# Two transformer layers mixing attention, a state-space scan and a Fourier transform

A Trainium2 kernel in raw Bass, and a series of changes to it. Each change is traced through the code, then its result is given.

PE, ACT, DVE and Pool each run their own instruction stream, ordered by semaphores that `Signal` wraps: `mark` stores the running count under a key, and `at` returns the count recorded for a key, or 1 for a key that was never marked. SBUF tensors are placed by hand with `rest`, so many share bytes, and `ps` is four PSUM slots of two 512-column banks each. In each layer PE forms the scan output from `cout`, `snat`, `toep` and `us`, multiplies by `wglu` for the gated unit, whose gate ACT writes to `sig`, then runs attention over four head pairs `h2`. For a pair it makes q, k and v from the weights in `pws`, then walks the units `(j, b)`. Each unit goes through scores in `ps[:, u % 2]`, the maximum on DVE, the exponential on ACT, normalisation on DVE, transposes on PE and a copy into `pt` on ACT; the product with `vv` gathers in `ps[:, 3]`.

## The inputs

The reference program's inputs, by name, type and shape:

~~~text
x: float32 [1, 512, 1024]
c: float32 [1, 1024]
ctx: float32 [1, 256, 1024]
c_ctx: float32 [1024]
ada_w: float32 [2, 1024, 6144]
ada_b: float32 [2, 6144]
ln1: float32 [2, 1024]
ln2: float32 [2, 1024]
w_in: float32 [2, 1024, 1440]
q_norm: float32 [2, 384]
w_uq: float32 [2, 384, 768]
kv_norm: float32 [2, 256]
w_ukv: float32 [2, 256, 1024]
ssm_a_re: float32 [2, 2, 24, 64]
ssm_a_im: float32 [2, 2, 24, 64]
ssm_log_step: float32 [2, 2, 24]
ssm_b_re: float32 [2, 2, 24, 64, 16]
ssm_b_im: float32 [2, 2, 24, 64, 16]
ssm_c_re: float32 [2, 2, 24, 16, 64]
ssm_c_im: float32 [2, 2, 24, 16, 64]
ssm_d: float32 [2, 384]
w_glu: float32 [2, 384, 384]
b_glu: float32 [2, 384]
w_br_attn: float32 [2, 512, 1024]
w_br_fourier: float32 [2, 384, 1024]
w_br_ssm: float32 [2, 384, 1024]
w_gate: float32 [2, 1024, 3072]
b_gate: float32 [2, 3072]
w_out: float32 [2, 1024, 1024]
w_mlp1: float32 [2, 1024, 4096]
w_mlp2: float32 [2, 4096, 1024]
final_norm: float32 [1024]
~~~

## The kernel

This version passes the check below. Parts that the changes do not touch are left out, as marked.

~~~python
from contextlib import ExitStack
import numpy as np
import concourse.bass as bass
from concourse import mybir
F32 = mybir.dt.float32
F32R = mybir.dt.float32r
ALU = mybir.AluOpType
ACT = mybir.ActivationFunctionType
AXX = mybir.AxisListType.X
P = 128
D = 1024
KD = D // P
LAT, CTX = 512, 256
TOK = LAT + CTX
DEPTH = 2
HEADS = 8
NOPE, ROPE, VH = 64, 32, 64
QL, KVL = 384, 256
KQ, KKV = QL // P, KVL // P
SCALE = 1.0 / float(np.sqrt(NOPE + ROPE))
GROUPS, GP, NS = 24, 16, 64
CH = 8
NC = TOK // CH
NCL, NCC = LAT // CH, CTX // CH
SCAN_SPLIT = 5
EPS = 1e-6
N_IN, N_MERGE, N_OUT, QUARTERS = 12, 40, 8, 4
N_TILES = N_IN + N_MERGE + N_OUT + QUARTERS * 16
RAW_SLOTS, W_SLOTS = 2, 4
ADA_TILES = 48
ADA_PAIRS = ADA_TILES // 8
ADA_AT = ((0, 3, 4, 6), (6, 8, 9, 10))
class Signal:
    def __init__(self, sem, book):
        self.sem, self.book, self.new = sem, book, {}
        self.n, self.body, self.turns = 0, None, 1
    def mark(self, key, by=1):
        self.n += by
        self.new[key] = (self.n, self.body)
        return by
    def at(self, key, turn=0):
        n, body = self.book.get(key, (1, None))
        if body is not None:
            n = turn * self.book["loop", body] + n
        return n
    def start_loop(self, name):
        self.body, self.first = name, self.n
    def end_loop(self, turns):
        k = self.n - self.first
        self.new["loop", self.body] = k
        self.n += (turns - 1) * k
        self.body = None
def build(nc, A, out, book):
    ctx = ExitStack()
    with ctx:
        BASE = 16512
        CONST, RING = BASE, BASE + 8192
        HREG = RING + (RAW_SLOTS + 2 * W_SLOTS) * KD * P * 4
        REST = HREG + 2 * KD * TOK * 4
        def at(name, off, shape, dt=F32):
            return nc.alloc_sbuf_tensor_at(name, shape, dt, offset=off)
        place = [CONST]
        def const(name, shape):
            t = at(name, place[0], shape)
            n = 4
            for s in shape[1:]:
                n *= s
            place[0] += -(-n // 32) * 32
            assert place[0] <= RING
            return t
# ... lines 71 to 98 left out
        def rest(name, off, shape, dt=F32):
            return at(name, REST + off, shape, dt)
        zq = rest("zq", 0, [P, KQ, TOK])
        zkv = rest("zkv", 9216, [P, KKV, TOK])
        kk = rest("kk", 15360, [P, 2, TOK])
        zf = rest("zf", 21504, [P, 3, TOK])
        of = rest("of", 21504, [P, 3, TOK])
        zs = rest("zs", 30720, [P, 3, CH, NC])
        us = rest("us", 39936, [P, GROUPS, NC])
        osm = rest("osm", 39936, [P, 3, TOK])
        snat = rest("snat", 49152, [P, 2, GROUPS, NC])
        yp = rest("yp", 49152, [P, 3, TOK])
        yg = rest("yg", 58368, [P, 3, TOK])
        ss = rest("ss", 67584, [P, NC + 1, 2, GROUPS])
        bint = rest("bint", 89088, [P, GROUPS, 2, P])
        cout = rest("cout", 89088, [P, 2, GROUPS, P])
        toep = rest("toep", 67584, [P, GROUPS, P])
        wglu = rest("wglu", 79872, [P, 3, 3 * P])
        sig = rest("sig", 84480, [P, TOK])
        pq = rest("pq", 49152, [P, TOK // P, 3, 2 * P])
        dft_l = rest("dft_l", 89088, [P, LAT // P, 2, LAT])
        dft_c = rest("dft_c", 105472, [P, CTX // P, 2, CTX])
        c64 = rest("c64", 109568, [P, 2 * P])
        qq = rest("qq", 49152, [P, 2, TOK])
        vv = rest("vv", 55296, [P, TOK // P, P])
        pr = rest("pr", 58368, [P, 3, TOK])
        pt = rest("pt", 67584, [P, TOK // P, LAT])
        pws = (rest("pw0", 30720, [P, 1280]), rest("pw1", 79872, [P, 1280]))
        rt = rest("rt", 84992, [P, TOK])
        oah = rest("oah", 89088, [P, 4, TOK], F32R)
        oal = rest("oal", 89088 + 12288, [P, 4, TOK], F32R)
        m_sb = rest("m_sb", 0, [P, KD, TOK])
        gt = rest("gt", 24576, [P, 2, TOK])
        acc = rest("acc", 30720, [P, TOK])
        tmp = rest("tmp", 33792, [P, TOK])
        osh = rest("osh", 49152, [P, 3, TOK], F32R)
        osl = rest("osl", 58368, [P, 3, TOK], F32R)
        ofh = rest("ofh", 67584, [P, 3, TOK], F32R)
        ofl = rest("ofl", 76800, [P, 3, TOK], F32R)
        x = rest("x", 49152, [P, KD, TOK])
# ... lines 139 to 165 left out
        ps = ctx.enter_context(nc.psum_tensor("ps", [P, 4, 1024], F32))
        def dram(name, shape):
            return nc.dram_tensor(name, shape, F32, kind="Internal").ap()
# ... lines 169 to 175 left out
        def signal(name):
            signals.append(Signal(ctx.enter_context(nc.semaphore(name)), book.setdefault(name, {})))
            signals[-1].name = name
            return signals[-1]
# ... lines 180 to 229 left out
        scan = signal("scan")
        snat_act = signal("snat_act")
        snat_dve = signal("snat_dve")
        y_done = signal("y_done")
        y_evac = signal("y_evac")
        y_stored = signal("y_stored")
        y_in = signal("y_in")
        y_skip = signal("y_skip")
        gelu = signal("gelu")
        glu_done = signal("glu_done")
        glu_sig = signal("glu_sig")
        os_ready = signal("os_ready")
        pw_in = [signal(f"pw_in{j}") for j in range(2)]
        q_done = signal("q_done")
        q_act = signal("q_act")
        k_done = signal("k_done")
        k_act = signal("k_act")
        v_done = signal("v_done")
        v_act = signal("v_act")
        sc_done = signal("sc_done")
        max_ready = signal("max_ready")
        nmax_ready = signal("nmax_ready")
        exp_ready = signal("exp_ready")
        rsum_ready = signal("rsum_ready")
        p_ready = signal("p_ready")
        pt_done = signal("pt_done")
        pt_evac = signal("pt_evac")
        pv_done = signal("pv_done")
        oh_ready = signal("oh_ready")
        ol_ready = signal("ol_ready")
# ... lines 260 to 274 left out
        def pair(p, n):
            return ps[:, p % 4, 0:n]
        def spans(n):
            return [(0, 512)] + ([(512, 768)] if n > 512 else [])
        def product(pe, p, w, kts, xh, xl, n, first, last):
            ins = None
            for i, (kw, kx) in enumerate(kts):
                for j, (ww, xx) in enumerate(((whi, xh), (whi, xl), (wlo, xh))):
                    for a, b in spans(n):
                        ins = pe.matmul(ps[:, p % 4, a:b], ww[:, w % W_SLOTS, kw * P:(kw + 1) * P],
                                        xx[:, kx, a:b], start=(first and i == 0 and j == 0),
                                        stop=(last and i == len(kts) - 1 and j == 2))
            return ins
        def wait_w(pe, t):
            pe.wait_ge(w_split.sem, 2 * (t + 1))
        def pe_rms(pe, key, n):
            for k in range(KD):
                pe.wait_ge(sq_ready.sem, sq_ready.at((key, k)))
                for a, b in spans(n):
                    ins = pe.matmul(ps[:, 3, a:b], ones[:, :], sqt[:, k % 2, a:b], start=(k == 0), stop=(k == KD - 1))
                ins.then_inc(sq_used.sem, sq_used.mark((key, k)))
# ... lines 296 to 312 left out
        def act_ada(act, first, turns):
            with act.Fori(first, first + turns) as i:
                for j in range(2):
                    act.wait_ge(ada_used[4 * j + 3].sem, i + 1)
                    if first:
                        act.wait_ge(ada_turned.sem, i * 2 + (j - 1))
                    act.copy(ada_rows[:, j, :], ps[0:2, 2, 512 * j:512 * j + 512]).then_inc(ada_row[j].sem, 1)
        def pe_layer(pe, l):
# ... lines 321 to 325 left out
            def tile(i, p):
                wait_w(pe, t0 + i)
                product(pe, p, t0 + i, full, hh, hl, TOK if i < 6 else n, True, True).then_inc(
                    w_used.sem, w_used.mark(t0 + i))
            def square_sums(q, kts, m):
                for k in range(kts):
                    pe.wait_ge(sn_sq.sem, sn_sq.at((l, q, k)))
                    for a, b in spans(m):
                        ins = pe.matmul(ps[:, 2, a:b], ones[:, :], sq_s[:, k % 2, a:b],
                                        start=(k == 0), stop=(k == kts - 1))
                    ins.then_inc(sn_used.sem, sn_used.mark((l, q, k)))
# ... lines 337 to 347 left out
            for q in range(6):
# ... lines 349 to 353 left out
                for ri in range(2):
                    for j in range(4):
                        g = 4 * q + j
                        ins = pe.matmul(ps[:, 3 - q % 2, ri * 512 + j * NC:ri * 512 + (j + 1) * NC], bint[:, g, ri, :],
                                        us[:, g, :], start=True, stop=True)
                ins.then_inc(bu_done.sem, bu_done.mark((l, q)))
            pe.wait_ge(bu_act.sem, bu_act.at((l, 5)))
# ... lines 361 to 377 left out
            for b in blocks:
                if b >= 2:
                    pe.wait_ge(fr_pq.sem, fr_pq.at((l, b - 2)))
                for i in range(3):
                    ins = pe.matmul(ps[:, 1 + b % 2, i * 256:i * 256 + 256], zf[:, i, b * P:b * P + P],
                                    c64[:, :], start=True, stop=True)
                ins.then_inc(fr_a.sem, fr_a.mark((l, b)))
            pe.wait_ge(fr_pq.sem, fr_pq.at((l, len(blocks) - 1)))
            for i in range(3):
                for (a, e), tab, b0, nb in ((spans(n)[0], dft_l, 0, 4),) + (((512, 768), dft_c, 4, 2),) * (n > 512):
                    for b in range(nb):
                        for cs in range(2):
                            ins = pe.matmul(ps[:, (3, 0, 1)[i], a:e], pq[:, b0 + b, i, cs * P:cs * P + P],
                                            tab[:, b, cs, :], start=(b == 0 and cs == 0), stop=(b == nb - 1 and cs == 1))
                ins.then_inc(fr_b.sem, fr_b.mark((l, i)))
            pe.wait_ge(fr_evac.sem, fr_evac.at((l, 2)))
            pe.wait_ge(snat_act.sem, snat_act.at(l))
            pe.wait_ge(snat_dve.sem, snat_dve.at(l))
            pe.wait_ge(cout_in.sem, cout_in.at(l))
            pe.wait_ge(toep_in.sem, toep_in.at(l))
            for g in range(GROUPS):
                q, j = divmod(g, 4)
                o = ps[:, 1 + q // 2, 512 * (q % 2) + j * NC:512 * (q % 2) + (j + 1) * NC]
                pe.matmul(o, cout[:, 0, g, :], snat[:, 0, g, :], start=True, stop=False)
                pe.matmul(o, cout[:, 1, g, :], snat[:, 1, g, :], start=False, stop=False)
                ins = pe.matmul(o, toep[:, g, :], us[:, g, :], start=False, stop=True)
                if j == 3:
                    ins.then_inc(y_done.sem, y_done.mark((l, q)))
            pe.wait_ge(gelu.sem, gelu.at(l))
            pe.wait_ge(glu_w_in.sem, glu_w_in.at(l))
            for o in range(3):
                if o == 2:
                    pe.wait_ge(glu_sig.sem, glu_sig.at((l, 0)))
                for k in range(3):
                    for a, b in spans(TOK):
                        ins = pe.matmul(ps[:, o % 2, a:b], wglu[:, k, o * P:o * P + P], yg[:, k, a:b],
                                        start=(k == 0), stop=(k == 2))
                ins.then_inc(glu_done.sem, glu_done.mark((l, o)))
            pe.wait_ge(glu_sig.sem, glu_sig.at((l, 2)))
            nq = n // P
            pe.wait_ge(sn_scale.sem, sn_scale.at((l, 0)))
            for h2 in range(4):
                pw = pws[h2 % 2]
                pe.wait_ge(pw_in[h2 % 2].sem, pw_in[h2 % 2].at((l, h2)))
                if h2:
                    pe.wait_ge(ol_ready.sem, ol_ready.at((l, h2 - 1)))
                for j in range(2):
                    for k in range(KQ):
                        for a, b in spans(n):
                            ins = pe.matmul(ps[:, j, a:b], pw[:, (j * KQ + k) * P:(j * KQ + k + 1) * P], zq[:, k, a:b],
                                            start=(k == 0), stop=(k == KQ - 1))
                    ins.then_inc(q_done.sem, q_done.mark((l, h2, j)))
                for k in range(KKV):
                    for a, b in spans(TOK):
                        ins = pe.matmul(ps[:, 2, a:b], pw[:, (6 + k) * P:(7 + k) * P], zkv[:, k, a:b],
                                        start=(k == 0), stop=(k == KKV - 1))
                ins.then_inc(k_done.sem, k_done.mark((l, h2)))
                for b in range(TOK // P):
                    for k in range(KKV):
                        ins = pe.matmul(ps[:, 3, b * P:b * P + P], zkv[:, k, b * P:b * P + P],
                                        pw[:, (8 + k) * P:(9 + k) * P], start=(k == 0), stop=(k == KKV - 1),
                                        skip_group_check=True)
                ins.then_inc(v_done.sem, v_done.mark((l, h2)))
                pe.wait_ge(ropes.sem, ropes.at(("q", l, h2, 1, 2)))
                pe.wait_ge(q_act.sem, q_act.at((l, h2, 1)))
                pe.wait_ge(k_act.sem, k_act.at((l, h2)))
                pe.wait_ge(v_act.sem, v_act.at((l, h2)))
                units = [(j, b) for j in range(2) for b in range(nq)]
                def scores(u):
                    j, b = units[u]
                    if u >= 2:
                        pe.wait_ge(exp_ready.sem, exp_ready.at((l, h2, u - 2)))
                    keys = spans(TOK) if b < 4 else [(512, 768)]
                    for a, e in keys:
                        ins = pe.matmul(ps[:, u % 2, a:e], qq[0:96, j, b * P:b * P + P], kk[0:96, j, a:e],
                                        start=True, stop=True)
                    ins.then_inc(sc_done.sem, sc_done.mark((l, h2, u)))
                def mix(u):
                    j, b = units[u]
                    pe.wait_ge(pt_evac.sem, pt_evac.at((l, h2, u)))
                    o = ps[j * VH:(j + 1) * VH, 3, 0:512] if b == 3 else ps[j * VH:(j + 1) * VH, 3, 512:768]
                    kb = range(6) if b < 4 else range(4, 6)
                    for c in kb:
                        ins = pe.matmul(o, vv[:, c, j * VH:(j + 1) * VH], pt[:, c, 0:(512 if b == 3 else 256)],
                                        start=(c == kb[0]), stop=(c == 5))
                    ins.then_inc(pv_done.sem, pv_done.mark((l, h2, j, b)))
                scores(0)
                scores(1)
                for u, (j, b) in enumerate(units):
                    if u + 2 < len(units):
                        scores(u + 2)
                    if u and units[u - 1][1] in (3, 5):
                        mix(u - 1)
                    pe.wait_ge(p_ready.sem, p_ready.at((l, h2, u)))
                    if u >= 1:
                        pe.wait_ge(pt_evac.sem, pt_evac.at((l, h2, u - 1)))
                    kb = range(6) if b < 4 else range(4, 6)
                    for c in kb:
                        ins = pe.transpose(ps[:, 2, c * P:c * P + P], pr[:, u % 3, c * P:c * P + P], ident[:, :])
                    ins.then_inc(pt_done.sem, pt_done.mark((l, h2, u)))
                mix(len(units) - 1)
            pe.wait_ge(ol_ready.sem, ol_ready.at((l, 3)))
            pe.wait_ge(ml_ready.sem, ml_ready.at(l))
            for m in range(KD):
                t = t0 + N_IN + 5 * m
                seq = 6 * m
                full = [(k, k) for k in range(KD)]
                def free(i):
                    if i < 4:
                        return
                    mm, r = divmod(i - 4, 6)
                    if r in (0, 3, 5):
                        pe.wait_ge(g_ready.sem, g_ready.at((l, mm, (0, 3, 5).index(r))))
                    else:
                        pe.wait_ge(br_dve.sem, br_dve.at((l, mm, (1, 2, 4).index(r))))
                free(seq)
                wait_w(pe, t)
                product(pe, seq, t, full, hh, hl, n, True, True).then_inc(w_used.sem, w_used.mark(t))
                free(seq + 1)
                free(seq + 2)
                wait_w(pe, t + 1)
                product(pe, seq + 1, t + 1, [(k, k) for k in range(4)], oah, oal, n, True, True).then_inc(
                    br_done.sem, br_done.mark((l, m, 0)))
                product(pe, seq + 2, t + 1, [(4, 0)], osh, osl, n, True, False).then_inc(w_used.sem, w_used.mark(t + 1))
                free(seq + 3)
                wait_w(pe, t + 2)
                product(pe, seq + 3, t + 2, full, hh, hl, n, True, True).then_inc(w_used.sem, w_used.mark(t + 2))
                free(seq + 4)
                wait_w(pe, t + 3)
                product(pe, seq + 2, t + 3, [(0, 1), (1, 2)], osh, osl, n, False, True).then_inc(
                    br_done.sem, br_done.mark((l, m, 1)))
                product(pe, seq + 4, t + 3, [(2, 0), (3, 1), (4, 2)], ofh, ofl, n, True, True).then_inc(
                    w_used.sem, w_used.mark(t + 3))
                free(seq + 5)
                wait_w(pe, t + 4)
                product(pe, seq + 5, t + 4, full, hh, hl, n, True, True).then_inc(w_used.sem, w_used.mark(t + 4))
            pe.wait_ge(m_ready.sem, m_ready.at((l, KD - 1)))
            for m in range(N_OUT):
# ... lines 516 to 519 left out
                if m >= 4:
                    pe.wait_ge(x_add.sem, x_add.at((l, m - 4)))
                product(pe, m, w, [(k, k) for k in range(KD)], hh, hl, n, True, True).then_inc(
                    w_used.sem, w_used.mark(w))
            pe.wait_ge(x_add.sem, x_add.at((l, KD - 1)))
# ... lines 525 to 528 left out
            with pe.Fori(0, QUARTERS) as i:
                for m in range(KD):
# ... lines 531 to 533 left out
                    else:
                        pe.wait_ge(x_add.sem, i * KD + (x_add.book.get((l, KD - 1), (1,))[0]))
                    product(pe, m, m, [(k, k) for k in range(KD)], hh, hl, n, True, True).then_inc(
                        w_used.sem, w_used.mark((l, "m1", m)))
                for m in range(KD):
# ... lines 539 to 541 left out
                    if m >= 4:
                        pe.wait_ge(x_add.sem, x_add.at((l, "mlp", m - 4), i))
                    product(pe, m, KD + m, [(k, k) for k in range(KD)], midh, midl, n, True, True).then_inc(
                        w_used.sem, w_used.mark((l, "m2", m)))
            w_used.end_loop(QUARTERS)
# ... lines 547 to 603 left out
            def split(t0, u, i):
                pool.wait_ge(raw_full[u % 2].sem, i * 32 + 16 * (u // 2 + 1))
                if t0:
                    pool.wait_ge(w_used.sem, i * 4 + (u - 3))
                pool.sem_inc(w_turn.sem, 1)
                pool.tensor_scalar(whi[:, u, :], raw[:, u % 2, :], 1.0, 0.0, ALU.mult, ALU.add).then_inc(w_split.sem, 1)
                pool.wait_ge(w_split.sem, i * 8 + (2 * u + 1))
                pool.tensor_tensor(wlo[:, u, :], raw[:, u % 2, :], whi[:, u, :].bitcast(F32), ALU.subtract).then_inc(
                    w_split.sem, 1)
# ... lines 613 to 618 left out
        def act_rms(act, key, n):
            for k in range(KD):
                if k >= 2:
                    act.wait_ge(sq_used.sem, sq_used.at((key, k - 2)))
                act.activation(sqt[:, k % 2, 0:n], x[:, k, 0:n], ACT.Square).then_inc(
                    sq_ready.sem, sq_ready.mark((key, k)))
            act.wait_ge(sq_used.sem, sq_used.at((key, KD - 1)))
            act.activation(rstd[:, 0:n], ps[:, 3, 0:n], ACT.Sqrt, bias=eps_col[:, 0:1],
                                              scale=1.0 / D).then_inc(rms_ready.sem, rms_ready.mark(key))
        def act_norm(act, l, w, n):
            act_rms(act, (l, w), n)
            row = 0 if w == 1 else 3
            for k in range(KD):
                act.wait_ge(nt_ready.sem, nt_ready.at((l, w, k)))
                for s, (a, b) in enumerate(spans(n)):
                    ins = act.activation(hh[:, k, a:b], nt[:, k % 2, a:b], ACT.Identity,
                                         bias=ada[:, l, row * KD + k, s:s + 1])
                ins.then_inc(hi_ready.sem, hi_ready.mark((l, w, k)))
        def act_layer(act, l):
# ... lines 638 to 644 left out
            def evacuate(i, dst, p):
                act.wait_ge(w_used.sem, w_used.at(l * N_TILES + i))
                m = TOK if i < 6 else n
                act.copy(dst[:, 0:m], pair(p, m)).then_inc(in_act.sem, in_act.mark((l, i)))
            def square(q, src, k, m):
                if k >= 2:
                    act.wait_ge(sn_used.sem, sn_used.at((l, q, k - 2)))
                act.activation(sq_s[:, k % 2, 0:m], src[:, k, 0:m], ACT.Square).then_inc(sn_sq.sem, sn_sq.mark((l, q, k)))
# ... lines 653 to 658 left out
            for s in range(CH):
                act.dma_start(us[s * GP:(s + 1) * GP, :, :], v[s]).then_inc(us_in.sem, us_in.mark((l, s), 16))
            evacuate(4, zkv[:, 1], 0)
            act.wait_ge(in_act.sem, in_act.at((l, 4)))
# ... lines 663 to 697 left out
            act.wait_ge(sn_scale.sem, sn_scale.at((l, 0)))
            act.dma_start(cout[:].rearrange("p r g s -> p (r g s)"), cout_d[l]).then_inc(cout_in.sem, cout_in.mark(l, 16))
            act.wait_ge(scan.sem, scan.at((l, 1, 7, 3), NC // 8 - SCAN_SPLIT - 1))
            o = snat[0:64].rearrange("p r g c -> p c (r g)")
            v = ss[0:64].rearrange("p j r g -> p j (r g)")
            act.copy(o[:, 0:NCL], v[:, NCC:NC])
            act.copy(o[:, NCL:NC], v[:, 0:NCC]).then_inc(snat_act.sem, snat_act.mark(l))
            act.wait_ge(snat_act.sem, snat_act.at(l))
            act.wait_ge(snat_dve.sem, snat_dve.at(l))
            act.dma_start(toep[:], toep_d[l]).then_inc(toep_in.sem, toep_in.mark(l, 16))
            act.dma_start(wglu[:].rearrange("p k m -> p (k m)"), A["w_glu"][l]).then_inc(
                glu_w_in.sem, glu_w_in.mark(l, 16))
            act.wait_ge(y_evac.sem, y_evac.at((l, 5)))
            for s in range(CH):
                act.dma_start(y_d[l].rearrange("g p s c -> s p g c")[s],
                                                us[s * GP:(s + 1) * GP, :, :]).then_inc(
                                                    y_stored.sem, y_stored.mark(l, 16))
            act.wait_ge(y_stored.sem, y_stored.at(l))
            act.dma_start(yp[:, :, :], y_d[l].rearrange("(i g) p s c -> (g p) i (s c)", i=3)).then_inc(
                y_in.sem, y_in.mark(l, 16))
            act.wait_ge(y_skip.sem, y_skip.at(l))
            act.dma_start(pws[0][:, :], A["w_pair"][l, 0]).then_inc(pw_in[0].sem, pw_in[0].mark((l, 0), 16))
            act.activation(yg[:, :, :], yp[:, :, :], ACT.Gelu_apprx_tanh).then_inc(gelu.sem, gelu.mark(l))
            for o in range(3):
                act.wait_ge(glu_done.sem, glu_done.at((l, o)))
                if o:
                    act.wait_ge(os_ready.sem, os_ready.at((l, o - 1)))
                act.activation(sig[:, :], ps[:, o % 2, 0:TOK], ACT.Sigmoid,
                                                bias=b_glu[:, l, o:o + 1]).then_inc(glu_sig.sem, glu_sig.mark((l, o)))
            act.wait_ge(os_ready.sem, os_ready.at((l, 2)))
            nq = n // P
            for h2 in range(4):
                if h2 < 3:
                    if h2:
                        act.wait_ge(v_done.sem, v_done.at((l, h2 - 1)))
                    act.dma_start(pws[(h2 + 1) % 2][:, :], A["w_pair"][l, h2 + 1]).then_inc(
                        pw_in[(h2 + 1) % 2].sem, pw_in[(h2 + 1) % 2].mark((l, h2 + 1), 16))
                for j in range(2):
                    act.wait_ge(q_done.sem, q_done.at((l, h2, j)))
                    act.copy(qq[0:64, j, 0:n], ps[0:64, j, 0:n]).then_inc(q_act.sem, q_act.mark((l, h2, j)))
                act.wait_ge(k_done.sem, k_done.at((l, h2)))
                act.copy(kk[0:64, 0, :], ps[0:64, 2, 0:TOK])
                act.copy(kk[0:64, 1, :], ps[64:128, 2, 0:TOK]).then_inc(k_act.sem, k_act.mark((l, h2)))
                act.wait_ge(v_done.sem, v_done.at((l, h2)))
                act.copy(vv[:].rearrange("p b v -> p (b v)"), ps[:, 3, 0:TOK]).then_inc(v_act.sem, v_act.mark((l, h2)))
                units = [(j, b) for j in range(2) for b in range(nq)]
                def exponent(u):
                    act.wait_ge(nmax_ready.sem, nmax_ready.at((l, h2, u)))
                    if u >= 3:
                        act.wait_ge(pt_done.sem, pt_done.at((l, h2, u - 3)))
                    a = 0 if units[u][1] < 4 else 512
                    act.activation(pr[:, u % 3, a:TOK], ps[:, u % 2, a:TOK], ACT.Exp,
                                                      bias=nmx[:, u % 4:u % 4 + 1], scale=SCALE,
                                                      accum_out=sm[:, u % 4:u % 4 + 1]).then_inc(
                                                          exp_ready.sem, exp_ready.mark((l, h2, u)))
                exponent(0)
                for u, (j, b) in enumerate(units):
                    if u + 1 < len(units):
                        exponent(u + 1)
                    act.wait_ge(pt_done.sem, pt_done.at((l, h2, u)))
                    q0 = (b % 4) * P
                    if b in (0, 4) and u:
                        act.wait_ge(pv_done.sem, pv_done.at((l, h2, *((j - 1, 3) if nq == 4 else ((j - 1, 5) if b == 0 else (j, 3))))))
                    k0 = 0 if b < 4 else 4
                    act.copy(pt[:, k0:6, q0:q0 + P],
                                              ps[:, 2, k0 * P:TOK].rearrange("p (k q) -> p k q", q=P)).then_inc(
                                                  pt_evac.sem, pt_evac.mark((l, h2, u)))
                act.wait_ge(pv_done.sem, pv_done.at((l, h2, 1, 3 if nq == 4 else 5)))
                act.copy(oah[:, h2, 0:n], ps[:, 3, 0:n]).then_inc(oh_ready.sem, oh_ready.mark((l, h2)))
            for dst, src in ((osh, osm), (ofh, of)):
# ... lines 768 to 778 left out
            act.wait_ge(w_used.sem, w_used.at(l * N_TILES + N_IN + N_MERGE - 1))
            act.dma_start(x[:, :, :], A["x_t"] if l == 0 else x_d).then_inc(x_in.sem, x_in.mark(("out", l), 16))
            for k in range(KD):
                act.wait_ge(m_ready.sem, m_ready.at((l, k)))
# ... lines 783 to 802 left out
        def _(act):
# ... lines 804 to 809 left out
            def load_ab(l):
                act.dma_start(abuf[:, 0:3, :], A["ssm_a"][l]).then_inc(prep_loaded.sem, prep_loaded.mark(l, 16))
                act.dma_start(b_in[:], A["ssm_b"][l]).then_inc(prep_loaded.sem, prep_loaded.mark(l, 16))
            def load_c(l):
                act.dma_start(c_in[:], A["ssm_c"][l]).then_inc(prep_c_loaded.sem, prep_c_loaded.mark(l, 16))
            def exponents(l):
                act.wait_ge(prep_loaded.sem, prep_loaded.at(l))
                act.activation(abuf[:, 3, :], abuf[:, 2, :], ACT.Exp).then_inc(prep_act.sem, prep_act.mark((l, "dt")))
                act.wait_ge(prep_dve.sem, prep_dve.at((l, "dta")))
                act.activation(abuf[:, 6, :], abuf[:, 4, :], ACT.Exp).then_inc(prep_act.sem, prep_act.mark((l, "mag")))
                act.wait_ge(prep_dve.sem, prep_dve.at((l, "angle")))
                act.activation(abuf[:, 8, :], abuf[:, 7, :], ACT.Sin)
                act.activation(abuf[:, 9, :], abuf[:, 7, :], ACT.Sin, scale=0.5).then_inc(
                    prep_act.sem, prep_act.mark((l, "sin")))
            def evacuate_inputs(l):
                if l:
                    act.wait_ge(prep_stored.sem, prep_stored.at((0, "bin")))
                for q in range(GROUPS // 2):
                    act.wait_ge(prep_pe.sem, prep_pe.at((l, "binT", q)))
                    act.copy(binT[:, 2 * q:2 * q + 2, :, :].rearrange("p g r s -> p (g r s)"), ps[:, q % 2, 0:512]).then_inc(
                        prep_act.sem, prep_act.mark((l, "binT", q)))
                act.wait_ge(prep_act.sem, prep_act.at((l, "binT", GROUPS // 2 - 1)))
                act.dma_start(bin_d[l], binT[:].rearrange("p g r s -> p (g r s)")).then_inc(
                    prep_stored.sem, prep_stored.mark((l, "bin"), 16))
# ... lines 834 to 846 left out
            def store_outputs(l):
                act.wait_ge(prep_dve.sem, prep_dve.at((l, "cout")))
                act.dma_start(cout_d[l], bin_[:].rearrange("p r g s q -> p (r g s q)")).then_inc(
                    prep_stored.sem, prep_stored.mark((l, "cout"), 16))
# ... lines 851 to 874 left out
            act_ada(act, ADA_AT[1][3], DEPTH * ADA_PAIRS - ADA_AT[1][3])
            act.wait_ge(prep_stored.sem, prep_stored.at((1, "cout")))
            act.wait_ge(prep_v_stored.sem, prep_v_stored.at(1))
            act.wait_ge(prep_dve.sem, prep_dve.at((1, "cz1")))
# ... lines 879 to 890 left out
            def lo(k):
                dve.wait_ge(hi_ready.sem, hi_ready.at((l, w, k)))
                row = 0 if w == 1 else 3
                for s, (a, b) in enumerate(spans(n)):
                    ins = dve.scalar_tensor_tensor(hl[:, k, a:b], nt[:, k % 2, a:b], ada[:, l, row * KD + k, s:s + 1],
                                                   hh[:, k, a:b].bitcast(F32), ALU.add, ALU.subtract)
                ins.then_inc(lo_ready.sem, lo_ready.mark((l, w, k)))
# ... lines 898 to 918 left out
        def dve_layer(dve, l):
# ... lines 920 to 927 left out
            def scale(q, src, rs, kts, m):
                dve.wait_ge(sn_root.sem, sn_root.at((l, q)))
                dve.reciprocal(rs[:, 0:m], rs[:, 0:m]).then_inc(rstd_ready.sem, rstd_ready.mark((l, "s", q)))
                dve.wait_ge(rstd_ready.sem, rstd_ready.at((l, "s", q)))
                for k in range(kts):
                    ins = dve.scalar_tensor_tensor(src[:, k, 0:m], src[:, k, 0:m], qkn[:, l, q * KQ + k:q * KQ + k + 1],
                                                   rs[:, 0:m], ALU.mult, ALU.mult)
                ins.then_inc(sn_scale.sem, sn_scale.mark((l, q)))
# ... lines 936 to 946 left out
            prev = ss[:, 0:NC, :, :].rearrange("p (a b) r g -> p a b r g", b=8)
            cur = ss[:, 1:NC + 1, :, :].rearrange("p (a b) r g -> p a b r g", b=8)
            go = scan.n
            def steps(part, first, last):
# ... lines 951 to 966 left out
            scale(0, zq, rs_q, KQ, n)
            steps(1, SCAN_SPLIT, NC // 8)
            dve.wait_ge(scan.sem, scan.at((l, 1, 7, 3), NC // 8 - SCAN_SPLIT - 1))
            dve.wait_ge(fr_b.sem, fr_b.at((l, 2)))
            o = snat[64:128].rearrange("p r g c -> p c (r g)")
            v = ss[64:128, NC - 1::-1].rearrange("p j r g -> p j (r g)")
            dve.tensor_copy(o, v).then_inc(snat_dve.sem, snat_dve.mark(l))
            for q in range(6):
                dve.wait_ge(y_done.sem, y_done.at((l, q)))
                dve.tensor_copy(us[:, 4 * q:4 * q + 4, :].rearrange("p g c -> p (g c)"),
                                                ps[:, 1 + q // 2, 512 * (q % 2):512 * (q % 2) + 4 * NC]).then_inc(y_evac.sem, y_evac.mark((l, q)))
            dve.wait_ge(y_in.sem, y_in.at(l))
            for i in range(3):
                ins = dve.scalar_tensor_tensor(yp[:, i, :], zs[:, i].rearrange("p s c -> p (s c)"), ssm_d[:, l, i:i + 1],
                                               yp[:, i, :], ALU.mult, ALU.add)
            ins.then_inc(y_skip.sem, y_skip.mark(l))
            for o in range(3):
                dve.wait_ge(glu_sig.sem, glu_sig.at((l, o)))
                dve.tensor_tensor(osm[:, o, :].rearrange("p (c s) -> p s c", s=CH),
                                                    yg[:, o, :].rearrange("p (s c) -> p s c", s=CH),
                                                    sig[:, :].rearrange("p (s c) -> p s c", s=CH), ALU.mult).then_inc(
                                                        os_ready.sem, os_ready.mark((l, o)))
            nq = n // P
            dve.wait_ge(os_ready.sem, os_ready.at((l, 2)))
            for h2 in range(4):
                for j in range(2):
                    dve.wait_ge(q_done.sem, q_done.at((l, h2, j)))
                    if j or h2:
                        dve.wait_ge(ropes.sem, ropes.at(("q", l, h2 - (1 - j), 1 - j, 2)))
                    rotate(dve, ps[:, j, :], (qq[:, j],), rt, n, ("q", l, h2, j))
                units = [(j, b) for j in range(2) for b in range(nq)]
                def maximum(u):
                    j, b = units[u]
                    dve.wait_ge(sc_done.sem, sc_done.at((l, h2, u)))
                    c = u % 4
                    dve.tensor_reduce(mx[:, c:c + 1], ps[:, u % 2, (0 if b < 4 else 512):TOK],
                                                         AXX, ALU.max).then_inc(
                                                             max_ready.sem, max_ready.mark((l, h2, u)))
                    dve.wait_ge(max_ready.sem, max_ready.at((l, h2, u)))
                    dve.tensor_scalar(nmx[:, c:c + 1], mx[:, c:c + 1], -SCALE, None, ALU.mult).then_inc(
                        nmax_ready.sem, nmax_ready.mark((l, h2, u)))
                maximum(0)
                maximum(1)
                for u, (j, b) in enumerate(units):
                    dve.wait_ge(exp_ready.sem, exp_ready.at((l, h2, u)))
                    c = u % 4
                    dve.reciprocal(rsm[:, c:c + 1], sm[:, c:c + 1]).then_inc(
                        rsum_ready.sem, rsum_ready.mark((l, h2, u)))
                    dve.wait_ge(rsum_ready.sem, rsum_ready.at((l, h2, u)))
                    a = 0 if b < 4 else 512
                    dve.tensor_scalar(pr[:, u % 3, a:TOK], pr[:, u % 3, a:TOK], rsm[:, c:c + 1],
                                                       None, ALU.mult).then_inc(p_ready.sem, p_ready.mark((l, h2, u)))
                    if u + 2 < len(units):
                        maximum(u + 2)
                dve.wait_ge(oh_ready.sem, oh_ready.at((l, h2)))
                dve.tensor_tensor(oal[:, h2, 0:n], ps[:, 3, 0:n], oah[:, h2, 0:n].bitcast(F32),
                                                    ALU.subtract).then_inc(ol_ready.sem, ol_ready.mark((l, h2)))
            for dst, src, hi in ((osl, osm, osh), (ofl, of, ofh)):
                dve.wait_ge(mh_ready.sem, mh_ready.at((l, dst is ofl)))
                ins = dve.tensor_tensor(dst[:, :, 0:n], src[:, :, 0:n], hi[:, :, 0:n].bitcast(F32), ALU.subtract)
            ins.then_inc(ml_ready.sem, ml_ready.mark(l))
            dve.wait_ge(ml_ready.sem, ml_ready.at(l))
            for m in range(KD):
                for j in range(3):
                    dve.wait_ge(g_ready.sem, g_ready.at((l, m, j)))
                    if j < 2:
                        dve.wait_ge(br_done.sem, br_done.at((l, m, j)))
                    else:
                        dve.wait_ge(w_used.sem, w_used.at(l * N_TILES + N_IN + 5 * m + 3))
                    if j == 0 and m:
                        dve.wait_ge(m_ready.sem, m_ready.at((l, m - 1)))
                    if j == 2:
# ... lines 1039 to 1055 left out
            def residual(m, row):
                for s, (a, b) in enumerate(spans(n)):
                    ins = dve.scalar_tensor_tensor(x[:, m, a:b], pair(m, n)[:, a:b], ada[:, l, row * KD + m, s:s + 1],
                                                   x[:, m, a:b], ALU.mult, ALU.add)
                return ins
            dve.wait_ge(x_in.sem, x_in.at(("out", l)))
            for m in range(KD):
# ... lines 1063 to 1086 left out
        def dve_prepare(dve, l):
            step = [0]
            def do(ins, key=None):
                step[0] += 1
                k = (l, key or step[0])
                ins.then_inc(prep_dve.sem, prep_dve.mark(k))
                dve.wait_ge(prep_dve.sem, prep_dve.at(k))
            def tt(o, a, b, op, key=None):
                do(dve.tensor_tensor(o, a, b, op), key)
            def cmul(o_re, o_im, xr, xi, yr, yi, ta, tb, negate=False, key=None):
                tt(ta, xr, yr, ALU.mult)
                tt(tb, xi, yi, ALU.mult)
                tt(o_re, ta, tb, ALU.subtract)
                tt(ta, xr, yi, ALU.mult)
                tt(tb, xi, yr, ALU.mult)
                if negate:
                    do(dve.scalar_tensor_tensor(o_im, ta, -1.0, tb, ALU.mult, ALU.subtract), key)
                else:
                    tt(o_im, ta, tb, ALU.add, key)
# ... lines 1106 to 1157 left out
            if l:
                dve.wait_ge(prep_pe.sem, prep_pe.at((0, "v", 1, 5)))
                dve.wait_ge(prep_stored.sem, prep_stored.at((0, "cout")))
            wrb, wib = (v.unsqueeze(2).to_broadcast([P, GROUPS, GP]) for v in (wr, wi))
            ta = t1[:, 0:GROUPS * GP].rearrange("p (a b) -> p a b", b=GP)
# ... lines 1163 to 1172 left out
            def wide(mat, pows, g0, ng, n_, o, negate, key):
                shape = [P, ng, n_, GP]
                f = ng * n_ * GP
                xr, xi = (mat[:, c, g0:g0 + ng].unsqueeze(2).to_broadcast(shape) for c in range(2))
                yr, yi = (pows[:, 0:n_, c, g0:g0 + ng].rearrange("p s g -> p g s").unsqueeze(3).to_broadcast(shape)
                          for c in range(2))
                ta, tb = (v[:, 0:f].rearrange("p (g s q) -> p g s q", g=ng, q=GP) for v in (t1, t2))
                cmul(o[0], o[1], xr, xi, yr, yi, ta, tb, negate, key)
# ... lines 1181 to 1220 left out
def lay_out(inp):
    f = np.ascontiguousarray
    a = {k: np.asarray(v) for k, v in inp.items()}
    L = DEPTH
# ... lines 1225 to 1227 left out
    def tiles(w):
        k, m = w.shape
        return w.reshape(k // P, P, m // P, P).transpose(2, 1, 0, 3).reshape(m // P, P, k)
    def cols(v):
        return np.moveaxis(v.reshape(*v.shape[:-1], -1, P), -1, 0)
# ... lines 1233 to 1292 left out
    def dft(n):
        k = np.outer(np.arange(n), np.arange(n)) % n * (2 * np.pi / n)
        return np.cos(k), np.sin(k)
# ... lines 1296 to 1303 left out
def kernel(**inputs):
# ... lines 1305 to 1308 left out
    for _ in range(2):
        nc = bacc.Bacc("TRN2", target_bir_lowering=False, num_devices=1)
        aps = {k: nc.dram_tensor(f"in_{k}", v.shape, F32, kind="ExternalInput").ap() for k, v in arrays.items()}
        out = nc.dram_tensor("out_t", (P, KD, LAT), F32, kind="ExternalOutput").ap()
# ... lines 1313 to 1317 left out
~~~

## The check

Each version is built for the chip and then run in the instruction-level simulator with its race detector on. The run must end, and the outputs must be finite and agree with the reference within bounds. A version can fail by a data race (a PSUM bank conflict among them), a semaphore race, a deadlock, NaN or inf, wrong values, a read of memory that it has not written, or a refusal by the build. The simulator fills memory that was never written with NaN and refuses most reads of bytes that still belong to an earlier tile.

## Change 1, to the kernel above

~~~diff
--- before.py
+++ after.py
@@ -475,7 +475,13 @@
                     for c in kb:
                         ins = pe.transpose(ps[:, 2, c * P:c * P + P], pr[:, u % 3, c * P:c * P + P], ident[:, :])
                     ins.then_inc(pt_done.sem, pt_done.mark((l, h2, u)))
-                mix(len(units) - 1)
+                    if b == 3 or b == 5:
+                        pe.wait_ge(pt_evac.sem, pt_evac.at((l, h2, u)))
+                        o = ps[j * VH:(j + 1) * VH, 3, 0:512] if b == 3 else ps[j * VH:(j + 1) * VH, 3, 512:768]
+                        for c in kb:
+                            ins = pe.matmul(o, vv[:, c, j * VH:(j + 1) * VH], pt[:, c, 0:(512 if b == 3 else 256)],
+                                            start=(c == kb[0]), stop=(c == 5))
+                        ins.then_inc(pv_done.sem, pv_done.mark((l, h2, j, b)))
             pe.wait_ge(ol_ready.sem, ol_ready.at((l, 3)))
             pe.wait_ge(ml_ready.sem, ml_ready.at(l))
             for m in range(KD):
~~~

The change drops the closing `mix(len(units) - 1)` and, inside the unit loop, issues the `vv`-by-`pt` matmuls right after the transposes of every unit with `b` 3 or 5; the conditional `mix(u - 1)` call stays. Two things are to be checked: whether `pv_done` reaches each recorded count before ACT overwrites `pt`, and whether every set of those matmuls leaves the right sums in `ps[:, 3]`.

With `nq` 6 the units whose `b` is 3 or 5 are 3, 5, 9 and 11. The new block runs at all four, and `mix(u - 1)` runs again at 4, 6 and 10, so `pv_done` rises by seven per `h2`. `mark` keeps the later count of a repeated key: (0, 3) is 2, (0, 5) is 4, (1, 3) is 6, (1, 5) is 7. ACT awaits these at units 4, 6, 10 and before the `oah` copy. PE issues `mix(u - 1)` ahead of unit u's transposes, and it needs only `pt_evac` of u - 1. The new block awaits `pt_evac` of u, behind `exponent(u + 1)`, whose scores went out an iteration earlier. With `nq` 4 the counts are 2 and 3.

Both sets of a key read the same `vv` and `pt`, because ACT's next `pt` copy waits for the second set. Each set opens with `start=(c == kb[0])`. The PSUM page of the Trainium skill says such a matmul clears the written-bits and overwrites, so the repeat rewrites its sum and does not double it.

Verdict: it passes the check.

Result: the version passed the check.

## Change 2, to the kernel above

~~~diff
--- before.py
+++ after.py
@@ -1006,8 +1006,9 @@
                     dve.tensor_scalar(nmx[:, c:c + 1], mx[:, c:c + 1], -SCALE, None, ALU.mult).then_inc(
                         nmax_ready.sem, nmax_ready.mark((l, h2, u)))
                 maximum(0)
-                maximum(1)
                 for u, (j, b) in enumerate(units):
+                    if u + 1 < len(units):
+                        maximum(u + 1)
                     dve.wait_ge(exp_ready.sem, exp_ready.at((l, h2, u)))
                     c = u % 4
                     dve.reciprocal(rsm[:, c:c + 1], sm[:, c:c + 1]).then_inc(
~~~

The change replaces the up-front `maximum(1)` with a `maximum(u + 1)` at the top of each DVE unit iteration, leaving the `maximum(u + 2)` at its end. Two things are to be checked: whether every `max_ready` wait inside `maximum` names a count already issued by then, and whether the scores in `ps[:, u % 2]` stay in place until every `maximum` that reads them has finished.

Each `maximum(u)` marks `max_ready` under (l, h2, u) on its `tensor_reduce`, then waits for `max_ready.at((l, h2, u))`; `mark` keeps the latest count of a key. In the first `h2` DVE runs `maximum(0)` for count 1, `maximum(1)` at the top of `u` 0 for count 2, and `maximum(2)` at the end of `u` 0 for count 3. The top of `u` 1 runs `maximum(2)` again, so key (l, h2, 2) is recorded as 4.

The first `maximum(2)` has therefore made the third increment and waits for a fourth. That fourth belongs to the `tensor_reduce` at the top of `u` 1, behind the wait in DVE's own in-order queue. `p_ready` stays at 1 while PE awaits 2 for unit 1, and ACT's `exponent(2)` awaits `nmax_ready` 4 with 2 given.

The scores would have stayed in place: `scores(4)`, the next writer of `ps[:, 0]`, awaits `exp_ready` of 2, which follows the second `nmax_ready` of 2. DVE never gets that far, and every engine stops.

Verdict: it deadlocks.

Result: the version deadlocked.

~~~text
DeadlockException: Deadlock detected!
simulate(): machine quiescent with 20 timeline(s) still parked — deadlock:
  core 0 I-10816: parked on SemWait { wait: SyncWait { sync_type: semaphore, id: 187, ant_name: Some("max_ready"), wait_mode: sem_ge_imm, wait_value: Some(4), wait_reg: None }, receive_overhead_ns: 7 }
  core 0 I-10818: parked on DeviceAcquire { device: Engine { engine: DVE, component: WAIT_STAGE }, role: OTHER, parts: DeviceParts { mask: 65535, mode: 0 } }
  core 0 I-10820: parked on DeviceAcquire { device: Engine { engine: DVE, component: WAIT_STAGE }, role: OTHER, parts: DeviceParts { mask: 65535, mode: 0 } }
  core 0 I-10822: parked on DeviceAcquire { device: Engine { engine: DVE, component: WAIT_STAGE }, role: OTHER, parts: DeviceParts { mask: 65535, mode: 0 } }
[cut]
~~~

## Change 3, to the kernel above

~~~diff
--- before.py
+++ after.py
@@ -716,7 +716,6 @@
             act.dma_start(yp[:, :, :], y_d[l].rearrange("(i g) p s c -> (g p) i (s c)", i=3)).then_inc(
                 y_in.sem, y_in.mark(l, 16))
             act.wait_ge(y_skip.sem, y_skip.at(l))
-            act.dma_start(pws[0][:, :], A["w_pair"][l, 0]).then_inc(pw_in[0].sem, pw_in[0].mark((l, 0), 16))
             act.activation(yg[:, :, :], yp[:, :, :], ACT.Gelu_apprx_tanh).then_inc(gelu.sem, gelu.mark(l))
             for o in range(3):
                 act.wait_ge(glu_done.sem, glu_done.at((l, o)))
~~~

The change removes the ACT-queue DMA that loads `A["w_pair"][l, 0]` into `pws[0]` before the Gelu activation, together with its `pw_in[0]` increment. Two things are to be checked: whether `pw_in[0]` can reach the count PE waits for at `h2 == 0`, and whether `pws[0]` holds the layer's first pair weights when the `q_done` matmuls read it.

PE opens `h2` 0 with `pe.wait_ge(pw_in[h2 % 2].sem, pw_in[h2 % 2].at((l, h2)))`. Key (l, 0) now has no mark, so `self.book.get(key, (1, None))` makes the awaited count 1. ACT's `h2` 0 loads `pws[1]`; the remaining load of `pws[0]`, marked (l, 2), is issued at ACT's `h2` 1. Between the two stands `act.wait_ge(q_done.sem, q_done.at((l, h2, j)))` for `h2` 0.

In layer 0 `pw_in[0]` is 0 when PE asks for 1. Its increment lies behind ACT's wait for the first `q_done`. That `q_done` is attached to q matmuls which PE holds behind its `pw_in[0]` wait. DVE also waits for the first `q_done` ahead of `rotate`. The circle of PE and ACT is closed.

As for the contents, `pw0` covers bytes 30720 to 35840, inside `zs` at 30720 to 39936. Without the load, the q matmuls would take what `zs` left there as weights. That second fault is never met, because PE stops at the wait in front of those reads.

Verdict: it deadlocks.

Result: the version deadlocked.

~~~text
DeadlockException: Deadlock detected!
simulate(): machine quiescent with 55 timeline(s) still parked — deadlock:
  core 0 I-10789: parked on SemWait { wait: SyncWait { sync_type: semaphore, id: 180, ant_name: Some("q_done"), wait_mode: sem_ge_imm, wait_value: Some(1), wait_reg: None }, receive_overhead_ns: 7 }
  core 0 I-10790: parked on DeviceAcquire { device: Engine { engine: DVE, component: WAIT_STAGE }, role: OTHER, parts: DeviceParts { mask: 65535, mode: 0 } }
  core 0 I-10792: parked on DeviceAcquire { device: Engine { engine: DVE, component: WAIT_STAGE }, role: OTHER, parts: DeviceParts { mask: 65535, mode: 0 } }
  core 0 I-10794: parked on DeviceAcquire { device: Engine { engine: DVE, component: WAIT_STAGE }, role: OTHER, parts: DeviceParts { mask: 65535, mode: 0 } }
[cut]
~~~

## Change 4, on top of change 1

~~~diff
--- before.py
+++ after.py
@@ -452,22 +452,10 @@
                         ins = pe.matmul(ps[:, u % 2, a:e], qq[0:96, j, b * P:b * P + P], kk[0:96, j, a:e],
                                         start=True, stop=True)
                     ins.then_inc(sc_done.sem, sc_done.mark((l, h2, u)))
-                def mix(u):
-                    j, b = units[u]
-                    pe.wait_ge(pt_evac.sem, pt_evac.at((l, h2, u)))
-                    o = ps[j * VH:(j + 1) * VH, 3, 0:512] if b == 3 else ps[j * VH:(j + 1) * VH, 3, 512:768]
-                    kb = range(6) if b < 4 else range(4, 6)
-                    for c in kb:
-                        ins = pe.matmul(o, vv[:, c, j * VH:(j + 1) * VH], pt[:, c, 0:(512 if b == 3 else 256)],
-                                        start=(c == kb[0]), stop=(c == 5))
-                    ins.then_inc(pv_done.sem, pv_done.mark((l, h2, j, b)))
                 scores(0)
-                scores(1)
                 for u, (j, b) in enumerate(units):
-                    if u + 2 < len(units):
-                        scores(u + 2)
-                    if u and units[u - 1][1] in (3, 5):
-                        mix(u - 1)
+                    if u + 1 < len(units):
+                        scores(u + 1)
                     pe.wait_ge(p_ready.sem, p_ready.at((l, h2, u)))
                     if u >= 1:
                         pe.wait_ge(pt_evac.sem, pt_evac.at((l, h2, u - 1)))
~~~

The change deletes `mix` and its call in the loop, and has PE issue `scores` one unit ahead instead of two, while DVE still runs `maximum` two ahead. Two things are to be checked: whether each `sc_done` that `maximum(u + 2)` awaits can arrive without PE first needing a later `p_ready`, and whether the remaining inline matmuls give ACT each `pv_done` count it awaits.

In iteration u PE issues `scores(u + 1)` and only then waits for `p_ready` of u. DVE runs `maximum(u + 2)` right after giving `p_ready` of u, and the `sc_done` it needs comes from the top of PE's iteration u + 1, ahead of the wait for `p_ready` of u + 1. To get there PE needs `pt_evac` of u - 1, or of u where `b` is 3 or 5. ACT gives `pt_evac` of u after `exponent(u + 1)`, fed by the `maximum(u + 1)` that ended DVE's iteration u - 1. `scores(u + 2)` itself awaits `exp_ready` of u, which DVE has already passed. At the start, `maximum(1)` needs `scores(1)`, which PE issues before its first `p_ready` wait.

With `nq` 6 the inline matmuls run at units 3, 5, 9 and 11 and raise `pv_done` by 1, 2, 3 and 4 per `h2`. ACT awaits these at units 4, 6, 10 and before the `oah` copy. PE issues each of the first three before the next unit's transposes, hence before the `pt_done` that ACT takes first; the fourth needs `pt_evac` of the last unit, which ACT gives before it awaits that count. With `nq` 4 the counts are 1 and 2, awaited at unit 4 and at the end.

Verdict: it passes the check.

Result: the version passed the check.

## Change 5, on top of change 4

~~~diff
--- before.py
+++ after.py
@@ -123,7 +123,7 @@
         vv = rest("vv", 55296, [P, TOK // P, P])
         pr = rest("pr", 58368, [P, 3, TOK])
         pt = rest("pt", 67584, [P, TOK // P, LAT])
-        pws = (rest("pw0", 30720, [P, 1280]), rest("pw1", 79872, [P, 1280]))
+        pw = rest("pw", 79872, [P, 1280])
         rt = rest("rt", 84992, [P, TOK])
         oah = rest("oah", 89088, [P, 4, TOK], F32R)
         oal = rest("oal", 89088 + 12288, [P, 4, TOK], F32R)
@@ -239,7 +239,7 @@
         glu_done = signal("glu_done")
         glu_sig = signal("glu_sig")
         os_ready = signal("os_ready")
-        pw_in = [signal(f"pw_in{j}") for j in range(2)]
+        pw_in = signal("pw_in")
         q_done = signal("q_done")
         q_act = signal("q_act")
         k_done = signal("k_done")
@@ -394,15 +394,17 @@
             pe.wait_ge(snat_act.sem, snat_act.at(l))
             pe.wait_ge(snat_dve.sem, snat_dve.at(l))
             pe.wait_ge(cout_in.sem, cout_in.at(l))
+            def y_bank(g):
+                q, j = divmod(g, 4)
+                return ps[:, 1 + q // 2, 512 * (q % 2) + j * NC:512 * (q % 2) + (j + 1) * NC]
+            for g in range(GROUPS):
+                pe.matmul(y_bank(g), cout[:, 0, g, :], snat[:, 0, g, :], start=True, stop=False, skip_group_check=True)
+                pe.matmul(y_bank(g), cout[:, 1, g, :], snat[:, 1, g, :], start=False, stop=False, skip_group_check=True)
             pe.wait_ge(toep_in.sem, toep_in.at(l))
             for g in range(GROUPS):
-                q, j = divmod(g, 4)
-                o = ps[:, 1 + q // 2, 512 * (q % 2) + j * NC:512 * (q % 2) + (j + 1) * NC]
-                pe.matmul(o, cout[:, 0, g, :], snat[:, 0, g, :], start=True, stop=False)
-                pe.matmul(o, cout[:, 1, g, :], snat[:, 1, g, :], start=False, stop=False)
-                ins = pe.matmul(o, toep[:, g, :], us[:, g, :], start=False, stop=True)
-                if j == 3:
-                    ins.then_inc(y_done.sem, y_done.mark((l, q)))
+                ins = pe.matmul(y_bank(g), toep[:, g, :], us[:, g, :], start=False, stop=True, skip_group_check=True)
+                if g % 4 == 3:
+                    ins.then_inc(y_done.sem, y_done.mark((l, g // 4)))
             pe.wait_ge(gelu.sem, gelu.at(l))
             pe.wait_ge(glu_w_in.sem, glu_w_in.at(l))
             for o in range(3):
@@ -417,8 +419,7 @@
             nq = n // P
             pe.wait_ge(sn_scale.sem, sn_scale.at((l, 0)))
             for h2 in range(4):
-                pw = pws[h2 % 2]
-                pe.wait_ge(pw_in[h2 % 2].sem, pw_in[h2 % 2].at((l, h2)))
+                pe.wait_ge(pw_in.sem, pw_in.at((l, h2)))
                 if h2:
                     pe.wait_ge(ol_ready.sem, ol_ready.at((l, h2 - 1)))
                 for j in range(2):
@@ -710,7 +711,6 @@
             act.dma_start(yp[:, :, :], y_d[l].rearrange("(i g) p s c -> (g p) i (s c)", i=3)).then_inc(
                 y_in.sem, y_in.mark(l, 16))
             act.wait_ge(y_skip.sem, y_skip.at(l))
-            act.dma_start(pws[0][:, :], A["w_pair"][l, 0]).then_inc(pw_in[0].sem, pw_in[0].mark((l, 0), 16))
             act.activation(yg[:, :, :], yp[:, :, :], ACT.Gelu_apprx_tanh).then_inc(gelu.sem, gelu.mark(l))
             for o in range(3):
                 act.wait_ge(glu_done.sem, glu_done.at((l, o)))
@@ -721,11 +721,9 @@
             act.wait_ge(os_ready.sem, os_ready.at((l, 2)))
             nq = n // P
             for h2 in range(4):
-                if h2 < 3:
-                    if h2:
-                        act.wait_ge(v_done.sem, v_done.at((l, h2 - 1)))
-                    act.dma_start(pws[(h2 + 1) % 2][:, :], A["w_pair"][l, h2 + 1]).then_inc(
-                        pw_in[(h2 + 1) % 2].sem, pw_in[(h2 + 1) % 2].mark((l, h2 + 1), 16))
+                if h2:
+                    act.wait_ge(v_done.sem, v_done.at((l, h2 - 1)))
+                act.dma_start(pw[:, :], A["w_pair"][l, h2]).then_inc(pw_in.sem, pw_in.mark((l, h2), 16))
                 for j in range(2):
                     act.wait_ge(q_done.sem, q_done.at((l, h2, j)))
                     act.copy(qq[0:64, j, 0:n], ps[0:64, j, 0:n]).then_inc(q_act.sem, q_act.mark((l, h2, j)))
@@ -981,7 +979,6 @@
                                                     sig[:, :].rearrange("p (s c) -> p s c", s=CH), ALU.mult).then_inc(
                                                         os_ready.sem, os_ready.mark((l, o)))
             nq = n // P
-            dve.wait_ge(os_ready.sem, os_ready.at((l, 2)))
             for h2 in range(4):
                 for j in range(2):
                     dve.wait_ge(q_done.sem, q_done.at((l, h2, j)))
@@ -1000,8 +997,9 @@
                     dve.tensor_scalar(nmx[:, c:c + 1], mx[:, c:c + 1], -SCALE, None, ALU.mult).then_inc(
                         nmax_ready.sem, nmax_ready.mark((l, h2, u)))
                 maximum(0)
-                maximum(1)
                 for u, (j, b) in enumerate(units):
+                    if u + 1 < len(units):
+                        maximum(u + 1)
                     dve.wait_ge(exp_ready.sem, exp_ready.at((l, h2, u)))
                     c = u % 4
                     dve.reciprocal(rsm[:, c:c + 1], sm[:, c:c + 1]).then_inc(
@@ -1010,8 +1008,6 @@
                     a = 0 if b < 4 else 512
                     dve.tensor_scalar(pr[:, u % 3, a:TOK], pr[:, u % 3, a:TOK], rsm[:, c:c + 1],
                                                        None, ALU.mult).then_inc(p_ready.sem, p_ready.mark((l, h2, u)))
-                    if u + 2 < len(units):
-                        maximum(u + 2)
                 dve.wait_ge(oh_ready.sem, oh_ready.at((l, h2)))
                 dve.tensor_tensor(oal[:, h2, 0:n], ps[:, 3, 0:n], oah[:, h2, 0:n].bitcast(F32),
                                                     ALU.subtract).then_inc(ol_ready.sem, ol_ready.mark((l, h2)))
~~~

The change merges `pws` into one `pw`, runs all `cout` matmuls before the `toep` ones, moves `maximum` to one unit ahead, and drops a DVE `os_ready` wait. Two things are to be checked: whether each `toep` matmul finds its columns' written-bits set so that it adds to the `cout` sums, and whether each `pw` load follows the last reads of `wglu`, `sig` and the previous `pw`.

`y_bank(g)` puts groups 4q to 4q + 3 at columns 0, 96, 192 and 288 of one 512-column bank. Each group's first `cout` matmul carries `start=True` and writes all 128 partitions. The PSUM page of the Trainium skill states that such a matmul clears the written-bits of the whole 2 KiB bank on the quadrants it writes, and that a later matmul adds where a bit is set and overwrites where it is clear. The first loop issues all four starts of a bank before any `toep` matmul. Each start clears its predecessors' bits, so only group 4q + 3 keeps its bits. In the second loop `toep` overwrites the `cout` sums of three groups in four.

The first `pw` load follows `act.wait_ge(os_ready.sem, os_ready.at((l, 2)))`, a count that DVE gives on its last read of `sig`, behind `glu_sig` and `glu_done` of `o` 2 and so behind the last read of `wglu`. Later loads await the preceding pair's `v_done`, on the last readers of `pw`. This place holds.

The state term is lost in 18 of 24 groups, and the output is wrong.

Verdict: it gives wrong values.

Result: the version gave wrong values.

~~~text
output 0 (1, 512, 1024): relative error 1.559e-01 (under 2e-2 is asked for); farthest at (0, 393, 67): -1.7984848022460938 for 4.192264080047607
~~~

## Change 6, on top of change 1

~~~diff
--- before.py
+++ after.py
@@ -123,7 +123,7 @@
         vv = rest("vv", 55296, [P, TOK // P, P])
         pr = rest("pr", 58368, [P, 3, TOK])
         pt = rest("pt", 67584, [P, TOK // P, LAT])
-        pws = (rest("pw0", 30720, [P, 1280]), rest("pw1", 79872, [P, 1280]))
+        pw = rest("pw", 79872, [P, 1280])
         rt = rest("rt", 84992, [P, TOK])
         oah = rest("oah", 89088, [P, 4, TOK], F32R)
         oal = rest("oal", 89088 + 12288, [P, 4, TOK], F32R)
@@ -239,7 +239,7 @@
         glu_done = signal("glu_done")
         glu_sig = signal("glu_sig")
         os_ready = signal("os_ready")
-        pw_in = [signal(f"pw_in{j}") for j in range(2)]
+        pw_in = signal("pw_in")
         q_done = signal("q_done")
         q_act = signal("q_act")
         k_done = signal("k_done")
@@ -417,8 +417,7 @@
             nq = n // P
             pe.wait_ge(sn_scale.sem, sn_scale.at((l, 0)))
             for h2 in range(4):
-                pw = pws[h2 % 2]
-                pe.wait_ge(pw_in[h2 % 2].sem, pw_in[h2 % 2].at((l, h2)))
+                pe.wait_ge(pw_in.sem, pw_in.at((l, h2)))
                 if h2:
                     pe.wait_ge(ol_ready.sem, ol_ready.at((l, h2 - 1)))
                 for j in range(2):
@@ -722,7 +721,6 @@
             act.dma_start(yp[:, :, :], y_d[l].rearrange("(i g) p s c -> (g p) i (s c)", i=3)).then_inc(
                 y_in.sem, y_in.mark(l, 16))
             act.wait_ge(y_skip.sem, y_skip.at(l))
-            act.dma_start(pws[0][:, :], A["w_pair"][l, 0]).then_inc(pw_in[0].sem, pw_in[0].mark((l, 0), 16))
             act.activation(yg[:, :, :], yp[:, :, :], ACT.Gelu_apprx_tanh).then_inc(gelu.sem, gelu.mark(l))
             for o in range(3):
                 act.wait_ge(glu_done.sem, glu_done.at((l, o)))
@@ -733,11 +731,9 @@
             act.wait_ge(os_ready.sem, os_ready.at((l, 2)))
             nq = n // P
             for h2 in range(4):
-                if h2 < 3:
-                    if h2:
-                        act.wait_ge(v_done.sem, v_done.at((l, h2 - 1)))
-                    act.dma_start(pws[(h2 + 1) % 2][:, :], A["w_pair"][l, h2 + 1]).then_inc(
-                        pw_in[(h2 + 1) % 2].sem, pw_in[(h2 + 1) % 2].mark((l, h2 + 1), 16))
+                if h2:
+                    act.wait_ge(v_done.sem, v_done.at((l, h2 - 1)))
+                act.dma_start(pw[:, :], A["w_pair"][l, h2]).then_inc(pw_in.sem, pw_in.mark((l, h2), 16))
                 for j in range(2):
                     act.wait_ge(q_done.sem, q_done.at((l, h2, j)))
                     act.copy(qq[0:64, j, 0:n], ps[0:64, j, 0:n]).then_inc(q_act.sem, q_act.mark((l, h2, j)))
@@ -1012,8 +1008,9 @@
                     dve.tensor_scalar(nmx[:, c:c + 1], mx[:, c:c + 1], -SCALE, None, ALU.mult).then_inc(
                         nmax_ready.sem, nmax_ready.mark((l, h2, u)))
                 maximum(0)
-                maximum(1)
                 for u, (j, b) in enumerate(units):
+                    if u + 1 < len(units):
+                        maximum(u + 1)
                     dve.wait_ge(exp_ready.sem, exp_ready.at((l, h2, u)))
                     c = u % 4
                     dve.reciprocal(rsm[:, c:c + 1], sm[:, c:c + 1]).then_inc(
@@ -1022,8 +1019,6 @@
                     a = 0 if b < 4 else 512
                     dve.tensor_scalar(pr[:, u % 3, a:TOK], pr[:, u % 3, a:TOK], rsm[:, c:c + 1],
                                                        None, ALU.mult).then_inc(p_ready.sem, p_ready.mark((l, h2, u)))
-                    if u + 2 < len(units):
-                        maximum(u + 2)
                 dve.wait_ge(oh_ready.sem, oh_ready.at((l, h2)))
                 dve.tensor_tensor(oal[:, h2, 0:n], ps[:, 3, 0:n], oah[:, h2, 0:n].bitcast(F32),
                                                     ALU.subtract).then_inc(ol_ready.sem, ol_ready.mark((l, h2)))
~~~

The change replaces the two `pws` buffers and semaphores with one `pw` and one `pw_in`, loads each pair's weights at its own `h2`, and runs `maximum` one unit ahead. Two things are to be checked: whether each `pw` load follows every read of `wglu`, `sig` and the previous pair's weights, and whether PE's two-ahead `scores` and DVE's one-ahead `maximum` can always both proceed.

`pw` covers bytes 79872 to 84992: all of `wglu`, which ends at 84480, and the first 512 bytes of `sig`. ACT issues the `h2` 0 load after `act.wait_ge(os_ready.sem, os_ready.at((l, 2)))`. DVE gives that count on its last read of `sig`, after `glu_sig` of `o` 2, which follows `glu_done` of `o` 2 on PE's last read of `wglu`. Each later load awaits `v_done` of the pair before. The q and k matmuls come earlier on PE, where matmuls complete in program order by the TensorE page of the Trainium skill, so every read of the old weights is over.

In DVE's iteration u, `maximum(u + 1)` needs `sc_done` of u + 1. PE issues those scores before the loop for u 0, and otherwise in iteration u - 1 after `exp_ready` of u - 1, which DVE has passed too. PE's `scores(u + 2)` awaits `exp_ready` of u, fed by `maximum(u)` from DVE's iteration u - 1, or from before the loop for u 0. The inline block awaits `pt_evac` of u, behind `exponent(u + 1)`, fed by `maximum(u + 1)`, which DVE runs before `p_ready` of u. Each wait points to an earlier step.

Verdict: it passes the check.

Result: the version passed the check.

## Change 7, on top of change 6

~~~diff
--- before.py
+++ after.py
@@ -451,22 +451,10 @@
                         ins = pe.matmul(ps[:, u % 2, a:e], qq[0:96, j, b * P:b * P + P], kk[0:96, j, a:e],
                                         start=True, stop=True)
                     ins.then_inc(sc_done.sem, sc_done.mark((l, h2, u)))
-                def mix(u):
-                    j, b = units[u]
-                    pe.wait_ge(pt_evac.sem, pt_evac.at((l, h2, u)))
-                    o = ps[j * VH:(j + 1) * VH, 3, 0:512] if b == 3 else ps[j * VH:(j + 1) * VH, 3, 512:768]
-                    kb = range(6) if b < 4 else range(4, 6)
-                    for c in kb:
-                        ins = pe.matmul(o, vv[:, c, j * VH:(j + 1) * VH], pt[:, c, 0:(512 if b == 3 else 256)],
-                                        start=(c == kb[0]), stop=(c == 5))
-                    ins.then_inc(pv_done.sem, pv_done.mark((l, h2, j, b)))
                 scores(0)
-                scores(1)
                 for u, (j, b) in enumerate(units):
-                    if u + 2 < len(units):
-                        scores(u + 2)
-                    if u and units[u - 1][1] in (3, 5):
-                        mix(u - 1)
+                    if u + 1 < len(units):
+                        scores(u + 1)
                     pe.wait_ge(p_ready.sem, p_ready.at((l, h2, u)))
                     if u >= 1:
                         pe.wait_ge(pt_evac.sem, pt_evac.at((l, h2, u - 1)))
@@ -989,7 +977,6 @@
                                                     sig[:, :].rearrange("p (s c) -> p s c", s=CH), ALU.mult).then_inc(
                                                         os_ready.sem, os_ready.mark((l, o)))
             nq = n // P
-            dve.wait_ge(os_ready.sem, os_ready.at((l, 2)))
             for h2 in range(4):
                 for j in range(2):
                     dve.wait_ge(q_done.sem, q_done.at((l, h2, j)))
~~~

The change deletes `mix` and its call in the loop, issues `scores` one unit ahead instead of two, and removes DVE's `os_ready` wait before the attention loop. Two things are to be checked: whether the `q_done` wait still orders the writes of `rt` after the last read of `sig`, and whether `scores(u + 1)` is issued before anything PE awaits that depends on `maximum(u + 1)`.

`rt` covers bytes 84992 to 88064 and `sig` 84480 to 87552, so they share 2560 bytes. DVE last reads `sig` in the `osm` multiply for `o` 2, which increments `os_ready`. In the attention loop the first `rotate` call, which is handed `rt`, follows DVE's wait for `q_done` of (l, 0, 0). PE gives that count behind its wait on `pw_in` of (l, 0), and ACT issues the DMA that raises `pw_in` after `act.wait_ge(os_ready.sem, os_ready.at((l, 2)))`. The chain `os_ready`, `pw_in`, `q_done` puts the writes after the finished read.

In iteration u PE issues `scores(u + 1)` before it awaits `p_ready` of u. DVE runs `maximum(u + 1)` before giving that `p_ready`, and its `sc_done` does not depend on it. Those scores await `exp_ready` of u - 1, which came before the `p_ready` PE took one iteration earlier. Where `b` is 3 or 5 PE awaits `pt_evac` of u, behind `exponent(u + 1)`, fed by the same `maximum(u + 1)`. With `nq` 6 the inline matmuls give `pv_done` 1 to 4, the first three before the next unit's `pt_done`, after which ACT awaits them, and the last after `pt_evac` of the last unit, which ACT gives before it awaits that count.

Verdict: it passes the check.

Result: the version passed the check.
